# Output stores of the earlier experts deferred and issued on the GpSimd DMA queue between the weight loads

A Trainium2 kernel in Tile, reviewed for correctness before it was run.

## The reference

~~~python
import numpy as np
def setup_inputs():
    n_experts, capacity, hidden, expert_hidden = 8, 256, 512, 2048
    return {
        "x": np.random.randn(n_experts, capacity, hidden).astype(np.float32),
        "w1": np.random.randn(n_experts, hidden, expert_hidden).astype(np.float32),
        "w2": np.random.randn(n_experts, expert_hidden, hidden).astype(np.float32),
        "b1": np.random.randn(n_experts, expert_hidden).astype(np.float32),
        "b2": np.random.randn(n_experts, hidden).astype(np.float32),
    }
def reference(x: np.ndarray, w1: np.ndarray, w2: np.ndarray,
              b1: np.ndarray, b2: np.ndarray) -> np.ndarray:
    h = np.matmul(x, w1) + b1[:, np.newaxis, :]
    h = np.maximum(h, 0)
    return (np.matmul(h, w2) + b2[:, np.newaxis, :]).astype(np.float32)
import numpy as _np_drawn
_drawn = setup_inputs
def setup_inputs():
    _np_drawn.random.seed(5911908)
    return _drawn()
~~~

## The kernel before

This version passed the check below.

~~~python
from contextlib import ExitStack
import concourse.bass as bass
import concourse.tile as tile
from concourse import bass_utils, mybir
from concourse.masks import make_identity
from concourse._compat import with_exitstack
@with_exitstack
def kernel_body(
    ctx: ExitStack,
    tc: tile.TileContext,
    x: bass.AP,
    w1: bass.AP,
    w2: bass.AP,
    b1: bass.AP,
    b2: bass.AP,
    out: bass.AP,
):
    nc = tc.nc
    fp32 = mybir.dt.float32
    fp16 = mybir.dt.float16
    E, T, H = x.shape
    M = w1.shape[2]
    P = 128
    nTB = T // P
    nKC = H // P
    nJ = M // P
    HH = H // 2
    LAG = 3
    nXF32 = 2
    def ordered(ins):
        return tc.keep_in_program_order(ins)
    singles = ctx.enter_context(tc.tile_pool(name="singles", bufs=1))
    w1_pool = ctx.enter_context(tc.tile_pool(name="w1", bufs=3))
    w2_pool = ctx.enter_context(tc.tile_pool(name="w2", bufs=3))
    w2t_pool = ctx.enter_context(tc.tile_pool(name="w2t", bufs=1))
    x_pool = ctx.enter_context(tc.tile_pool(name="xp", bufs=4))
    xT_pool = ctx.enter_context(tc.tile_pool(name="xTp", bufs=2))
    hT_pool = ctx.enter_context(tc.tile_pool(name="hT", bufs=LAG + 2))
    out_pool = ctx.enter_context(tc.tile_pool(name="outp", bufs=2))
    psum_x = ctx.enter_context(tc.tile_pool(name="psum_x", bufs=1, space=bass.MemoryType.PSUM))
    psum_h = ctx.enter_context(tc.tile_pool(name="psum_h", bufs=3, space=bass.MemoryType.PSUM))
    psum_o = ctx.enter_context(tc.tile_pool(name="psum_o", bufs=2, space=bass.MemoryType.PSUM))
    ident = singles.tile([P, P], fp32)
    ident16 = singles.tile([P, P], fp16)
    ones1 = singles.tile([1, P], fp16)
    b2_sb = singles.tile([1, E * H], fp16)
    b1_rows = singles.tile([E * 2, M // 2], fp32)
    b1T = singles.tile([P, nJ, E], fp32)
    x16 = [None] * E
    xT = [None] * E
    w1_sb = [None] * E
    w2_sb = [None] * E
    hT = [None] * E
    def load_x(e):
        x16[e] = x_pool.tile([P, nTB, H], fp16, tag="x16", name="x16")
        ordered(nc.gpsimd.dma_start(
            out=x16[e], in_=x[e].rearrange("(p tb) h -> p tb h", tb=nTB)
        ))
    def load_w1(e):
        w1_sb[e] = w1_pool.tile([P, nKC, M], fp16, tag="w1", name="w1sb")
        ordered(nc.gpsimd.dma_start(
            out=w1_sb[e], in_=w1[e].rearrange("(p kc) m -> p kc m", kc=nKC)
        ))
    def load_w2(e):
        src = w2[e].rearrange("(p j) h -> p j h", j=nJ)
        w2_sb[e] = []
        if e < E - 1:
            t = w2_pool.tile([P, nJ, H], fp16, tag="w2", name="w2sb")
            step = nJ if e < E - 2 else nJ // 2
            for lo in range(0, nJ, step):
                ordered(nc.gpsimd.dma_start(out=t[:, lo : lo + step, :], in_=src[:, lo : lo + step, :]))
                w2_sb[e].append((lo, lo + step, 0, H, t[:, lo : lo + step, :]))
            return
        for lo, hi, c0, c1 in (
            (0, 4, 0, H), (4, 8, 0, H), (8, 12, 0, H), (12, 14, 0, H),
            (14, 16, 0, HH), (14, 16, HH, H),
        ):
            t = w2t_pool.tile([P, hi - lo, c1 - c0], fp16, tag=f"w2_{lo}_{c0}", name=f"w2_{lo}_{c0}")
            ordered(nc.gpsimd.dma_start(out=t, in_=src[:, lo:hi, c0:c1]))
            w2_sb[e].append((lo, hi, c0, c1, t))
    def transposes(e):
        pt = psum_x.tile([P, nKC, T], fp16, tag="psx", name="psx")
        for kc in range(nKC):
            for tb in range(nTB):
                ordered(nc.tensor.transpose(
                    out=pt[:, kc, tb * P : (tb + 1) * P],
                    in_=x16[e][:, tb, :].rearrange("p (q kc) -> p q kc", kc=nKC)[:, :, kc],
                    identity=ident16,
                ))
        xT[e] = xT_pool.tile([P, nKC, T], fp16, tag="xT", name="xT")
        nc.vector.tensor_copy(out=xT[e], in_=pt)
    def first_product(e):
        hT[e] = hT_pool.tile([P, nJ, T], fp16, tag="hT", name="hT")
        for j in range(nJ):
            ph = psum_h.tile([P, T], fp32, tag="ph", name="ph")
            for kc in range(nKC):
                ordered(nc.tensor.matmul(
                    out=ph,
                    lhsT=w1_sb[e][:, kc, :].rearrange("p (q j) -> p q j", j=nJ)[:, :, j],
                    rhs=xT[e][:, kc, :],
                    start=(kc == 0),
                    stop=(kc == nKC - 1),
                ))
            nc.scalar.activation(
                out=hT[e][:, j, :],
                in_=ph,
                func=mybir.ActivationFunctionType.Relu,
                bias=b1T[:, j, e : e + 1],
                scale=1.0,
            )
            if j == nJ // 2 and e + 1 < E:
                transposes(e + 1)
    def store(e, po, c0, c1, split):
        w = c1 - c0
        out_sb = out_pool.tile([P, nTB, w], fp32, tag=f"out{w}", name=f"out{w}")
        nc.vector.tensor_copy(out=out_sb[:, 0, :], in_=po[0])
        nc.scalar.copy(out=out_sb[:, 1, :], in_=po[1])
        dst = out[e].rearrange("(p tb) h -> p tb h", tb=nTB)[:, :, c0:c1]
        if split:
            nc.sync.dma_start(out=dst[:, 0, :], in_=out_sb[:, 0, :])
            nc.scalar.dma_start(out=dst[:, 1, :], in_=out_sb[:, 1, :])
        else:
            nc.sync.dma_start(out=dst, in_=out_sb)
    def second_product(e):
        if e < E - 1:
            blocks = [(0, H, psum_o, "po")]
        else:
            blocks = [(0, HH, psum_o, "po"), (HH, H, psum_h, "ph")]
        acc = {}
        for c0, c1, pool, tag in blocks:
            for tb in range(nTB):
                t = pool.tile(
                    [P, c1 - c0], fp32, tag=tag if tag == "ph" else f"{tag}{tb}", name=f"acc{tb}"
                )
                acc[c0, tb] = t
                ordered(nc.tensor.matmul(
                    out=t,
                    lhsT=ones1,
                    rhs=b2_sb[0:1, e * H + c0 : e * H + c1],
                    start=True,
                    stop=False,
                ))
        for lo, hi, p0, p1, t in w2_sb[e]:
            mine = [b for b in blocks if p0 <= b[0] and b[1] <= p1]
            for tb in range(nTB):
                for j in range(lo, hi):
                    for c0, c1, _, _ in mine:
                        ordered(nc.tensor.matmul(
                            out=acc[c0, tb],
                            lhsT=hT[e][:, j, tb * P : (tb + 1) * P],
                            rhs=t[:, j - lo, c0 - p0 : c1 - p0],
                            start=False,
                            stop=(j == nJ - 1),
                        ))
            if hi == nJ:
                for c0, c1, _, _ in mine:
                    store(e, [acc[c0, tb] for tb in range(nTB)], c0, c1, e == E - 1)
    x32 = singles.tile([P, nXF32, nTB, H], fp32)
    for e in range(nXF32):
        (nc.sync if e == 0 else nc.scalar).dma_start(out=x32[:, e], max_dma_last_dim=2048, in_=x[e].rearrange("(p tb) h -> p tb h", tb=nTB))
    nc.scalar.dma_start(out=b1_rows, in_=b1.rearrange("e (s i) -> (e s) i", s=2))
    load_w1(0)
    ordered(nc.gpsimd.dma_start(
        out=b2_sb,
        in_=b2.rearrange("e h -> (e h)").rearrange("(o f) -> o f", o=1),
    ))
    make_identity(nc, ident)
    make_identity(nc, ident16)
    nc.vector.memset(ones1, 1.0)
    for e in range(nXF32):
        x16[e] = x_pool.tile([P, nTB, H], fp16, tag="x16", name="x16")
        nc.vector.tensor_copy(out=x16[e], in_=x32[:, e])
    pb = psum_x.tile([P, nJ, E, 2], fp32, tag="psx", name="pb")
    for j in range(nJ):
        for s in range(2):
            ordered(nc.tensor.matmul(
                out=pb[s * 64 : (s + 1) * 64, j, :, :],
                lhsT=b1_rows.rearrange("r (q j) -> r q j", j=nJ)[:, :, j],
                rhs=ident[0 : 2 * E, 0 : 2 * E],
                start=True,
                stop=True,
            ))
    for s in range(2):
        nc.vector.tensor_copy(
            out=b1T[s * 64 : (s + 1) * 64, :, :], in_=pb[s * 64 : (s + 1) * 64, :, :, s]
        )
    transposes(0)
    loads = []
    for s in range(1, E + LAG):
        if s < E:
            if s >= nXF32:
                loads.append((load_x, s))
            loads.append((load_w1, s))
        if s >= LAG:
            loads.append((load_w2, s - LAG))
    n = 0
    def issue_until(done):
        nonlocal n
        while n < len(loads) and not done():
            loads[n][0](loads[n][1])
            n += 1
    for s in range(E + LAG):
        issue_until(lambda: (
            (min(s + 2, E - 1) < E and w1_sb[min(s + 2, E - 1)] is not None)
            and (s + 2 < LAG or w2_sb[min(s + 2 - LAG, E - 1)] is not None)
        ))
        if s < E:
            first_product(s)
        if s >= LAG:
            second_product(s - LAG)
_INS = ['x', 'w1', 'w2', 'b1', 'b2']
_OUTS = [((8, 256, 512), 'float32')]
def kernel(**inputs):
    import numpy as _np
    import concourse.bacc as _bacc
    import concourse.tile as _tile
    from concourse import mybir as _mybir
    from concourse.bass_utils import run_bass_kernel_spmd as _run
    nc = _bacc.Bacc("TRN2", target_bir_lowering=False, num_devices=1)
    arrays, args = {}, []
    for name in _INS:
        a = _np.ascontiguousarray(inputs[name])
        if a.dtype.kind in "iu":
            a = a.astype(_np.int64)
        arrays[f"in_{name}_dram"] = a
        args.append(nc.dram_tensor(f"in_{name}_dram", a.shape, _mybir.dt.from_np(a.dtype), kind="ExternalInput").ap())
    for i, (shape, dtype) in enumerate(_OUTS):
        dt = _mybir.dt.from_np(_np.dtype(dtype))
        args.append(nc.dram_tensor(f"out_{i}_dram", shape, dt, kind="ExternalOutput").ap())
    with _tile.TileContext(nc) as tc:
        kernel_body(tc, *args)
    r = _run(nc, [arrays], core_ids=[0])
    got = tuple(r.results[0][f"out_{i}_dram"] for i in range(len(_OUTS)))
    return got[0]
~~~

## The change

The kernel runs eight experts of a two-layer MLP, with the second product trailing the first by `LAG` experts and all weight loads issued in a fixed order on the GpSimd queue. This version places the output stores of experts 0 to 4 in that same queue. `store` records the destination and the SBUF tile in `pending`, and a `flush` entry in `loads` issues the DMA behind a later `load_w2`. Output traffic then takes a chosen place among the weight loads instead of competing with them from the sync queue, while the last three experts store directly as before.

~~~diff
--- before.py
+++ after.py
@@ -50,8 +50,9 @@
     xT = [None] * E
     w1_sb = [None] * E
     w2_sb = [None] * E
     hT = [None] * E
+    pending = {}
     def load_x(e):
         x16[e] = x_pool.tile([P, nTB, H], fp16, tag="x16", name="x16")
         ordered(nc.gpsimd.dma_start(
             out=x16[e], in_=x[e].rearrange("(p tb) h -> p tb h", tb=nTB)
@@ -109,8 +110,11 @@
                 scale=1.0,
             )
             if j == nJ // 2 and e + 1 < E:
                 transposes(e + 1)
+    def flush(e):
+        for dst, src in pending.pop(e, ()):
+            ordered(nc.gpsimd.dma_start(out=dst, in_=src))
     def store(e, po, c0, c1, split):
         w = c1 - c0
         out_sb = out_pool.tile([P, nTB, w], fp32, tag=f"out{w}", name=f"out{w}")
         nc.vector.tensor_copy(out=out_sb[:, 0, :], in_=po[0])
@@ -118,8 +122,10 @@
         dst = out[e].rearrange("(p tb) h -> p tb h", tb=nTB)[:, :, c0:c1]
         if split:
             nc.sync.dma_start(out=dst[:, 0, :], in_=out_sb[:, 0, :])
             nc.scalar.dma_start(out=dst[:, 1, :], in_=out_sb[:, 1, :])
+        elif e + LAG < E:
+            pending[e] = [(dst, out_sb)]
         else:
             nc.sync.dma_start(out=dst, in_=out_sb)
     def second_product(e):
         if e < E - 1:
@@ -192,8 +198,10 @@
                 loads.append((load_x, s))
             loads.append((load_w1, s))
         if s >= LAG:
             loads.append((load_w2, s - LAG))
+            if s >= 2 * LAG:
+                loads.append((flush, s - 2 * LAG))
     n = 0
     def issue_until(done):
         nonlocal n
         while n < len(loads) and not done():
~~~

## The check

The check is the build for the chip, then a run in the instruction-level simulator with its race detector on. The run must end, and the outputs must be finite and agree with the reference within bounds. The ways it can end:

A. it passes
B. a data race: two accesses to the same memory (SBUF, PSUM or DRAM) that nothing orders, a PSUM bank conflict among them
C. a semaphore race: a wait that different increments can meet, or an increment or clear that is not ordered with a wait and can change what the wait sees
D. deadlock or hang: instructions wait on each other for ever, whether the build finds the cycle, the simulator stops, or the run times out
E. NaN or inf turns up in an output or on the way
F. wrong values: finite, but they differ from the reference by more than the check allows
G. a read of memory that was never written or still holds another tile's data, or an access out of bounds
H. the build refuses the kernel: no space, an operand or instruction that the hardware rules do not allow, or a check of the builder such as low-precision accumulation
I. the chip stops the program with an error

## The review, before the run

**Whether every deferred store is issued (highest risk).** `store` defers when `e + LAG < E`, so for e = 0..4. The list gets `loads.append((flush, s - 2 * LAG))` for s = 6..10, so it holds flush 0..4. The sets match, but being in the list is not being issued. Only `issue_until` walks the list, and it stops once its `done` lambda is true. That lambda looks only at `w1_sb` and `w2_sb`.

The tail of `loads` is: x6, w1 6, w2 3, flush 0, x7, w1 7, w2 4, flush 1, w2 5, flush 2, w2 6, flush 3, w2 7, flush 4.

- s=3: stops after w2 2; `second_product(0)` sets `pending[0]`.
- s=4: needs w1 6 and w2 3, stops before flush 0; `pending[1]` is set.
- s=5: flush 0, x7, w1 7, w2 4; `pending[2]` is set.
- s=6: flush 1, w2 5; `pending[3]` is set.
- s=7: flush 2, w2 6; `pending[4]` is set.
- s=8: needs `w2_sb[7]`: flush 3, w2 7, then `done()` is true. Flush 4 remains.
- s=9 and s=10: `min(s + 2 - LAG, E - 1)` is 7 and `w2_sb[7]` is set, so `done()` is true before any issue.

Nothing drains `loads` or `pending` after the loop. Flush 4, the last entry, is never called, and no DMA ever writes `out[4]`. Before the change the last entry was `load_w2(7)`, which the condition itself demanded, so the same stopping rule was complete.

**Flush ahead of its store.** `pending.pop(e, ())` would silently drop a store if called too early. Flush 0..3 come at s = 5..8, and their entries were set at s = 3..6, so those four are sound.

**Output tile slots.** Tag `out512` has 2 slots. Expert 2 reuses expert 0's slot; flush 0 is traced at s=5 before `second_product(2)`. Flushes 1, 2 and 3 likewise precede the stores of 3, 4 and 5. A later expert reuses expert 4's slot, whose only accessors are the two copies, so it is released and overwritten. There is no hang, but expert 4's result is lost on chip.

**Queue cycles.** On GpSimd, flush 0 waits for the copies of expert 0. Those need w2 0 and `hT[0]`, both loaded or computed from earlier queue entries. w2 4 behind it needs `second_product(1)`, whose `out512` slot is free. w2 5 behind flush 1 needs the matmuls of expert 2, not its store. w2 7 uses its own `w2t` tiles. No cycle found.

**Data ordering.** Tile sees the DVE and ScalarE writes of `out_sb` and the DMA read, so it emits the waits. Experts write disjoint slices of `out`. No race found.

**Shapes and dtypes.** Destination and source are fp32 `[128, 2, 512]`, the same access patterns as the former sync DMA. GpSimd DMA reads SBUF, not PSUM. Safe.

**PSUM.** Banks are unchanged: 1 for `psum_x`, 3 for `ph`, 4 for `po0`/`po1`, which makes 8. The accumulation flags are untouched.

**Numerics.** The fp16 path is unchanged from the version that passed.

**Symptom.** The 256×512 block of expert 4 in the output tensor stays unwritten. The simulator fills unwritten memory with NaN, so the finiteness check should fail first. If the output buffer started as zeros, the failure would be wrong values instead.

The place that deserves the least trust is the stopping condition of `issue_until` against the trailing `(flush, 4)` entry.

A 2%, B 1%, C 1%, D 3%, E 74%, F 14%, G 4%, H 1%, I 0%.

Forecast: E.

## The result

The version produced NaN or inf.

~~~text
output 0 (8, 256, 512): relative error nan (under 2e-2 is asked for); farthest at (4, 0, 0): nan for 525.9523315429688; 131072 of 1048576 elements are not finite
~~~

## The repair

A later version passed the same check. Against the failing version:

~~~diff
--- before.py
+++ after.py
@@ -24,8 +24,11 @@
     nTB = T // P
     nKC = H // P
     nJ = M // P
-    HH = H // 2
+    HL = 320
     LAG = 3
+    LATE = (5, 6)
+    RING = (0, 1, 2, 3, 4) + LATE
+    PARTS = {}
     nXF32 = 2
     def ordered(ins):
         return tc.keep_in_program_order(ins)
@@ -36,7 +39,7 @@
     x_pool = ctx.enter_context(tc.tile_pool(name="xp", bufs=4))
     xT_pool = ctx.enter_context(tc.tile_pool(name="xTp", bufs=2))
     hT_pool = ctx.enter_context(tc.tile_pool(name="hT", bufs=LAG + 2))
-    out_pool = ctx.enter_context(tc.tile_pool(name="outp", bufs=2))
+    out_pool = ctx.enter_context(tc.tile_pool(name="outp", bufs=3))
     psum_x = ctx.enter_context(tc.tile_pool(name="psum_x", bufs=1, space=bass.MemoryType.PSUM))
     psum_h = ctx.enter_context(tc.tile_pool(name="psum_h", bufs=3, space=bass.MemoryType.PSUM))
     psum_o = ctx.enter_context(tc.tile_pool(name="psum_o", bufs=2, space=bass.MemoryType.PSUM))
@@ -65,20 +68,18 @@
     def load_w2(e):
         src = w2[e].rearrange("(p j) h -> p j h", j=nJ)
         w2_sb[e] = []
-        if e < E - 1:
-            t = w2_pool.tile([P, nJ, H], fp16, tag="w2", name="w2sb")
-            step = nJ if e < E - 2 else nJ // 2
-            for lo in range(0, nJ, step):
-                ordered(nc.gpsimd.dma_start(out=t[:, lo : lo + step, :], in_=src[:, lo : lo + step, :]))
-                w2_sb[e].append((lo, lo + step, 0, H, t[:, lo : lo + step, :]))
-            return
-        for lo, hi, c0, c1 in (
-            (0, 4, 0, H), (4, 8, 0, H), (8, 12, 0, H), (12, 14, 0, H),
-            (14, 16, 0, HH), (14, 16, HH, H),
-        ):
-            t = w2t_pool.tile([P, hi - lo, c1 - c0], fp16, tag=f"w2_{lo}_{c0}", name=f"w2_{lo}_{c0}")
-            ordered(nc.gpsimd.dma_start(out=t, in_=src[:, lo:hi, c0:c1]))
-            w2_sb[e].append((lo, hi, c0, c1, t))
+        t = w2_pool.tile([P, nJ, H], fp16, tag="w2", name="w2sb")
+        step = nJ if e < E - 2 else nJ // 2
+        for lo in range(0, nJ, step):
+            ordered(nc.gpsimd.dma_start(out=t[:, lo : lo + step, :], in_=src[:, lo : lo + step, :]))
+            w2_sb[e].append((lo, lo + step, 0, H, t[:, lo : lo + step, :]))
+    def load_w2_piece(e, lo, hi, c0, c1):
+        t = w2t_pool.tile([P, hi - lo, c1 - c0], fp16, tag=f"w2_{lo}_{c0}", name=f"w2_{lo}_{c0}")
+        src = w2[e].rearrange("(p j) h -> p j h", j=nJ)
+        ordered(nc.gpsimd.dma_start(out=t, in_=src[:, lo:hi, c0:c1]))
+        if w2_sb[e] is None:
+            w2_sb[e] = []
+        w2_sb[e].append((lo, hi, c0, c1, t))
     def transposes(e):
         pt = psum_x.tile([P, nKC, T], fp16, tag="psx", name="psx")
         for kc in range(nKC):
@@ -112,26 +113,29 @@
             if j == nJ // 2 and e + 1 < E:
                 transposes(e + 1)
     def flush(e):
-        for dst, src in pending.pop(e, ()):
-            ordered(nc.gpsimd.dma_start(out=dst, in_=src))
+        dst, src = pending.pop(e)
+        ordered(nc.gpsimd.dma_start(out=dst, in_=src))
     def store(e, po, c0, c1, split):
         w = c1 - c0
-        out_sb = out_pool.tile([P, nTB, w], fp32, tag=f"out{w}", name=f"out{w}")
+        pool = out_pool if w == H else singles
+        out_sb = pool.tile([P, nTB, w], fp32, tag=f"out{c0}_{w}", name=f"out{w}")
         nc.vector.tensor_copy(out=out_sb[:, 0, :], in_=po[0])
         nc.scalar.copy(out=out_sb[:, 1, :], in_=po[1])
         dst = out[e].rearrange("(p tb) h -> p tb h", tb=nTB)[:, :, c0:c1]
-        if split:
+        if split and c1 == H:
             nc.sync.dma_start(out=dst[:, 0, :], in_=out_sb[:, 0, :])
             nc.scalar.dma_start(out=dst[:, 1, :], in_=out_sb[:, 1, :])
-        elif e + LAG < E:
-            pending[e] = [(dst, out_sb)]
+        elif e in RING:
+            pending[e] = (dst, out_sb)
         else:
-            nc.sync.dma_start(out=dst, in_=out_sb)
+            step = P // PARTS.get(e, 1)
+            for lo in range(0, P, step):
+                nc.sync.dma_start(out=dst[lo : lo + step], in_=out_sb[lo : lo + step])
     def second_product(e):
         if e < E - 1:
             blocks = [(0, H, psum_o, "po")]
         else:
-            blocks = [(0, HH, psum_o, "po"), (HH, H, psum_h, "ph")]
+            blocks = [(0, HL, psum_o, "po"), (HL, H, psum_h, "ph")]
         acc = {}
         for c0, c1, pool, tag in blocks:
             for tb in range(nTB):
@@ -191,31 +195,36 @@
             out=b1T[s * 64 : (s + 1) * 64, :, :], in_=pb[s * 64 : (s + 1) * 64, :, :, s]
         )
     transposes(0)
-    loads = []
-    for s in range(1, E + LAG):
+    ring = []
+    for s in range(1, E + LAG - 1):
         if s < E:
             if s >= nXF32:
-                loads.append((load_x, s))
-            loads.append((load_w1, s))
+                ring.append((s - 2, load_x, (s,)))
+            ring.append((s - 2, load_w1, (s,)))
         if s >= LAG:
-            loads.append((load_w2, s - LAG))
-            if s >= 2 * LAG:
-                loads.append((flush, s - 2 * LAG))
-    n = 0
-    def issue_until(done):
-        nonlocal n
-        while n < len(loads) and not done():
-            loads[n][0](loads[n][1])
-            n += 1
+            ring.append((s - 2, load_w2, (s - LAG,)))
+        if s >= 2 * LAG:
+            ring.append((s - 2, flush, (s - 2 * LAG,)))
+    e = E - LAG - 1
+    for piece in (
+        (0, 4, 0, H), (4, 7, 0, H), (7, 10, 0, H), (10, 12, 0, H),
+        (12, 14, 0, HL), (14, 16, 0, HL), (12, 14, HL, H), (14, 16, HL, H),
+    ):
+        ring.append((0, load_w2_piece, (E - 1,) + piece))
+        if e in RING and e not in LATE:
+            ring.append((e + LAG + 1, flush, (e,)))
+            e += 1
+    for e in LATE:
+        ring.append((e + LAG + 1, flush, (e,)))
     for s in range(E + LAG):
-        issue_until(lambda: (
-            (min(s + 2, E - 1) < E and w1_sb[min(s + 2, E - 1)] is not None)
-            and (s + 2 < LAG or w2_sb[min(s + 2 - LAG, E - 1)] is not None)
-        ))
+        while ring and ring[0][0] <= s:
+            _, put, args = ring.pop(0)
+            put(*args)
         if s < E:
             first_product(s)
         if s >= LAG:
             second_product(s - LAG)
+    assert not ring and not pending
 _INS = ['x', 'w1', 'w2', 'b1', 'b2']
 _OUTS = [((8, 256, 512), 'float32')]
 def kernel(**inputs):
~~~

## Which parts matter

Each of these was run through the same check:

- only the part of the repair at lines 39 to 39 (from `out_pool = ctx.enter_context(tc.tile_pool(name="outp", bufs=2))`) of the failing version: produced NaN or inf, as before
- only the part of the repair at lines 68 to 119 (from `if e < E - 1:`) of the failing version: was refused by the build ("ValueError: not enough values to unpack (expected 2, got 1) /   line 238, in kernel: kernel_body(tc, *args) /   line 210, in kernel_body: issue_until(lambda: (")
- the repair without its part at lines 39 to 39 (from `out_pool = ctx.enter_context(tc.tile_pool(name="outp", bufs=2))`) of the failing version: passed the check
- the repair without its part at lines 123 to 129 (from `if split:`) of the failing version: was refused by the build ("ValueError: not enough values to unpack (expected 2, got 1) /   line 246, in kernel: kernel_body(tc, *args) /   line 220, in kernel_body: put(*args)")
- the repair without its part at lines 194 to 219 (from `loads = []`) of the failing version: produced NaN or inf, as before

## Why

**The lines.** The change defers a store with `elif e + LAG < E:` / `pending[e] = [(dst, out_sb)]`, which covers e = 0 to 4. It schedules the matching DMAs with `loads.append((flush, s - 2 * LAG))`, placed after `load_w2` in the same pass. The last pass, s=10, therefore ends the list with w2 7 and then flush 4.

**The order of events.** Only `issue_until` walks the list. Its loop is `while n < len(loads) and not done():`, and the condition asks only whether `w1_sb[min(s + 2, E - 1)]` and `w2_sb[min(s + 2 - LAG, E - 1)]` are set.

- At s=7, `second_product(4)` sets `pending[4]`.
- At s=8, the condition needs `w2_sb[7]`. Flush 3 and w2 7 are issued, the condition becomes true, and `n` stops on flush 4.
- At s=9 and s=10, both indices are clamped to 7 and both lists are filled. The condition is true before the loop body runs once.

No code after the loop empties `loads` or `pending`. No DMA that writes `out[4]` is ever created. Nothing then waits for that DMA, so the build and the run finish normally.

**The message.** The simulator fills unwritten memory with NaN. One expert's block is 256 × 512 = 131072 elements. The tool reports "131072 of 1048576 elements are not finite" and names (4, 0, 0). The message gives a count and one position, not a list, but both fit expert 4 exactly.

**Why the old list was complete.** Before the change the last entry was `load_w2(7)`, which the condition itself demanded. The stopping rule did not change; an entry that it does not ask for was put at the end.

**The repair.** The rewrite of the scheduling gives each entry a trip number and issues with `while ring and ring[0][0] <= s:`. Flush 4 becomes `ring.append((e + LAG + 1, flush, (e,)))`, due at trip 8, after `pending[4]` is set at trip 7. The latest entry, flush 6, is due at trip 10, which is the last trip. This cures the fault, because every store is issued. The closing `assert not ring and not pending` would turn any remaining leftover into a build error.

The runs agree. The repair without its part at lines 194 to 219 still produced NaN or inf. That combination keeps the old stopping rule while `RING` also defers experts 5 and 6. By the code it leaves out 4, 5 and 6 unwritten, but the printed result does not say which blocks were bad.

**Parts that are not the cure.** The change to `bufs=3` is not: alone it still produced NaN or inf, and the repair without it passed. `load_w2_piece` is called by the new ring, and the `store` part now records a bare tuple that the new `flush` unpacks. The two refusals with "not enough values to unpack (expected 2, got 1)" come from mixing the old one-element list with the new unpacking, so they say nothing about the NaN. `HL` and the finer pieces concern how the last expert is split, and `LATE` adds experts 5 and 6 to the deferred stores.

**Not settled.** No run applied the scheduling part alone. Appending nothing and merely placing `flush` before `load_w2` in each pass would, by the same trace, reach flush 4 at s=8; this is not run.

## On a chip

Yes: no instruction writes `out[4]`, so on a chip that block would keep whatever its output buffer held before the run, with nothing in the program to report it. This rests on the kernel's code; the NaN itself comes from the simulator's fill, and what a chip's buffer would contain is not shown.

## The review in hindsight

The review was right in cause and letter. The deciding step was to separate two questions: "The sets match, but being in the list is not being issued." Checking only that `flush` covers the same experts as `e + LAG < E` would have closed the suspicion wrongly.

It then counted the list out trip by trip, evaluated the clamped condition at s=8, 9 and 10, and found flush 4 left over. It also explained why the same rule had been complete before. The predicted symptom, the 256×512 block of expert 4 unwritten, matches the reported count of 131072 and the position (4, 0, 0).

The 14 per cent kept for wrong values was tied to one stated uncertainty, the initial content of the output buffer, and the run settled it as NaN. The runs shown reveal no flaw in its trace of the stores.

## What to carry to other kernels

When work is moved from the place where it is produced into a deferred list, check that the list is walked to its end, not only that it has an entry for every item. Evaluate the stopping condition on the last trips with clamped indices, and look at whatever stands behind the last entry the condition asks for. A final assertion that the list and the pending table are empty makes a store left behind in either of them visible at build time. Here the missing output DMA caused no hang or race, and the count and position of the non-finite elements pointed to the missing block.
